# Two-layer transformer trunk with Strassen products, attention, pooling, gates and feed-forward

A Trainium2 kernel in Tile, and a series of changes to it. Each change is traced through the code, then its result is given.

The trunk keeps the residual x in SBUF and computes its large matrix products with a seven-product Strassen scheme, in which strassen walks ORDER and accumulates several kinds into one PSUM pair of banks. Each F32 operand of these products is split into a high and a low F32R part, and three matmuls per pair of tiles form one product. In mix, generators for attention, pooling and norms are advanced step by step through side(t), beside the Strassen products; ATT, POOL, HEADS, FORMS and the pairs (1, 2) and (4, 17) in mix give most of the steps. Temporary tiles share slots by tag, a tile takes its slot at its first write, and semaphores generated from the tile accesses order the engines. The wrappers in Engines keep the instructions of each engine in program order.

## The inputs

The reference program's inputs, by name, type and shape:

~~~text
x: float32 [1, 512, 1024]
ln_ffn1: float32 [2, 1024]
w_ffn1_gu: float32 [2, 1024, 5632]
w_ffn1_down: float32 [2, 2816, 1024]
ln_mix: float32 [2, 1024]
w_in: float32 [2, 1024, 3328]
pool_w: float32 [2, 4, 128, 128]
pool_scale: float32 [2, 512]
w_pool_branch: float32 [2, 512, 1024]
q_norm: float32 [2, 64]
k_norm: float32 [2, 64]
sinks: float32 [2, 8]
w_attn_branch: float32 [2, 512, 1024]
w_out: float32 [2, 1024, 1024]
ln_ffn2: float32 [2, 1024]
w_ffn2_gu: float32 [2, 1024, 5632]
w_ffn2_down: float32 [2, 2816, 1024]
~~~

## The kernel

This version passes the check below. Parts that the changes do not touch are left out, as marked.

~~~python
import math
from contextlib import ExitStack
import numpy as np
import concourse.bass as bass
import concourse.tile as tile
from concourse import mybir
from concourse._compat import with_exitstack
F32 = mybir.dt.float32
F32R = mybir.dt.float32r
BF16 = mybir.dt.bfloat16
I32 = mybir.dt.int32
AF = mybir.ActivationFunctionType
ALU = mybir.AluOpType
AX = mybir.AxisListType
PSUM = bass.MemoryType.PSUM
P = 128
L = 2
S = 512
D = 1024
KT = D // P
FF = 2816
HT = S // 2
ORDER = ("a11", "s1", "s2", "a12", "s3", "s4", "a22")
B11, T1, T2, T3, T4, B21, B22 = range(7)
TS = T2, T3, T4
AT = {"a11": 0, "s1": 1, "s2": 2, "a12": 0, "s3": 1, "s4": 2, "a22": 0}
OF = {"a11": B11, "s1": T1, "s2": T2, "a12": B21, "s3": T3, "s4": B22, "a22": T4}
NB = S // P
HQ = 8
HKV = 2
G = 4
HD = 64
ROT = 16
EPS = 1e-6
WIN = (2, 4, 8, 16)
CH = 1024
NEG = -1e30
TB = 6
RAW = 7
HI, LO = 4, 3
WARM = 20
START = 3
HEADS = ((-2, 0, 0), (1, 4, 4), (6, 10, 10), (10, 13, 13))
ATT = tuple(tuple(START + 3 * n + d for d in (0, 1, 2, 3, 4, 5, 6, 7, 9, 10, 11)) for n in range(8))
POOL = ((2, 3, 16, 18, 19), (9, 12, 20, 21, 22), (15, 18, 20, 23, 25), (20, 21, 22, 24, 26))
FORMS = dict(
    h_a11=23, l_a11=24, s1=24, h_s1=25, l_s1=26, s3=27, s2=28, h_s2=28, h_a12=28, l_s2=29, l_a12=30, h_s3=29,
    l_s3=30, h_s4=30, a22=31, l_s4=31, h_a22=32, l_a22=32,
)
C_ID = 0
C_LQ = C_ID + P
C_LT = C_LQ + P
C_COS = C_LT + P
C_SIN = C_COS + NB * ROT
C_WC = C_SIN + NB * ROT
C_N = C_WC + 4 * 16
def _consts():
# ... lines 58 to 68 left out
    c[:, C_SIN:C_SIN + NB * ROT] = ss.reshape(P, -1)
    for g, w in enumerate(WIN):
        t = np.arange(16)
        c[:, C_WC + g * 16:C_WC + (g + 1) * 16] = (w / np.minimum(t + 1, w))[None, :]
    return c
def groups(start):
    g = [(0, (384, 384)), (768, (512, 512)), (1792, (512, 512))]
    return g if start else [g[1], g[0], g[2]]
class InOrder:
    def __init__(self, tc, engine):
        self.tc, self.engine = tc, engine
    def __getattr__(self, name):
        call = getattr(self.engine, name)
        return lambda *args, **kw: self.tc.keep_in_program_order(call(*args, **kw))
class Parts:
    def __init__(self, parts):
        self.parts = parts
    def tile(self, *args, **kw):
        self.parts.append(self.parts.pop(0))
        return self.parts[-1]
class Engines:
    def __init__(self, tc):
        nc = tc.nc
        self.tensor, self.vector, self.scalar, self.gpsimd, self.sync = (
            InOrder(tc, e) for e in (nc.tensor, nc.vector, nc.scalar, nc.gpsimd, nc.sync)
        )
@with_exitstack
def trunk(ctx, tc, x0, xT, consts, vecs, rows, w_g4, w_g3, w_d8, w_d6, w_kv, w_uq, w_pool, w_gate, w_br, w_out, out):
    nc = Engines(tc)
    pool = lambda name, bufs, **kw: ctx.enter_context(tc.tile_pool(name=name, bufs=bufs, **kw))
# ... lines 99 to 101 left out
    cst = cp.tile([P, C_N], F32, name="cst")
    vec = cp.tile([P, L, 3 * KT + 4], F32, name="vec")
    row = cp.tile([P, L, 2 * HD + HQ], F32, name="row")
    ones = cp.tile([P, P], F32, name="ones")
    x = xp.tile([P, NB, D], F32, name="x")
    nc.scalar.dma_start(out=vec, in_=vecs)
    nc.gpsimd.memset(ones, 1.0)
    warm = cp.tile([P, 2 * P], BF16, name="warm_in")
    nc.vector.memset(warm, 0.0)
    with tc.tile_pool(name="pw", bufs=1, space=PSUM, reuse_waits="tile") as pw:
        cold = pw.tile([P, S], F32, name="cold")
        for _ in range(WARM):
            nc.tensor.matmul(cold[:, :2 * P], warm[:, :P], warm, start=True, stop=True)
    nc.scalar.activation(out=sp.tile([P, 1], F32, name="warm"), in_=ones[:, 0:1], func=AF.Silu)
    ident = cst[:, C_ID:C_ID + P]
    def bc(ap, n, where=1):
        return ap.unsqueeze(where).broadcast_to([*ap.shape[:where], n, *ap.shape[where:]])
    def temp(name, dt=F32):
        return tp.tile([P, S], dt, name=name, tag="t")
    def halves(t):
        return t.rearrange("p (i t) -> p i t", t=HT)
    unsettled, slow = [], []
    def settle():
        while unsettled:
            unsettled.pop(0)()
            tick()
    def tick(n=1):
        for _ in range(min(n, len(slow))):
            slow.pop(0)()
    def halve(hi, lo, src):
        nc.scalar.copy(out=hi, in_=src)
        unsettled.append(lambda: nc.vector.tensor_tensor(out=lo, in0=src, in1=hi.bitcast(F32), op=ALU.subtract))
# ... lines 134 to 142 left out
    class Weights:
# ... lines 144 to 177 left out
        def add(self, kind, n, src=None, more=None, of=None):
            c = dict(kind=kind, n=n, src=src, more=more, of=of, uses=2, raw=None)
            self.plan.append(c)
            if src is not None:
                self.loads.append(c)
            return c
        def block(self, w, sizes, order, start=False, between=(), moved=False):
            name, first = {}, len(self.loads)
            src = {"a11": ((0, 0), None), "s1": ((1, 0), (1, 1)), "s3": ((0, 0), (1, 0)), "a12": ((0, 1), None),
# ... lines 187 to 205 left out
        def fetch(self, c, issue=True):
            c["raw"] = rw.tile([P, CH], F32, name="raw")
# ... lines 208 to 210 left out
        def issue(self, c):
            nc.sync.dma_start(out=c["raw"][:, :c["n"]], in_=c["src"])
            if c["more"] is not None:
                nc.gpsimd.dma_start(out=c["raw"][:, :c["n"]], in_=c["more"], accum_op=ALU.add)
# ... lines 215 to 219 left out
        def add_up(self, upto):
            while self.summed < len(self.plan):
# ... lines 222 to 224 left out
                if c["of"] is not None:
# ... lines 226 to 228 left out
                    if a["of"] is None:
                        c["raw"] = self.sums.tile([P, CH], F32, name="sums")
# ... lines 231 to 240 left out
        def high(self, upto):
            while len(self.hi) < min(upto, self.summed):
                c = self.plan[len(self.hi)]
                self.hi.append(wh_.tile([P, CH], F32R, name="wh"))
                nc.scalar.copy(out=self.hi[-1][:, :c["n"]], in_=c["raw"][:, :c["n"]])
                c["uses"] -= 1
        def low(self, upto):
            while len(self.lo) < min(upto, len(self.hi)):
                i = len(self.lo)
                c, n = self.plan[i], self.plan[i]["n"]
                self.lo.append(wl_.tile([P, CH], F32R, name="wl"))
                nc.vector.tensor_tensor(
                    out=self.lo[-1][:, :n], in0=c["raw"][:, :n], in1=self.hi[i].bitcast(F32)[:, :n], op=ALU.subtract
                )
                c["uses"] -= 1
                tick(2)
                if "then" in c:
                    after, part = c["then"]
                    after["raw"] = c["raw"]
                    nc.gpsimd.dma_start(out=c["raw"][:, :n], in_=part, accum_op=ALU.add)
        def parts_of_first(self, k):
            c = self.plan[0]
            if k == 0:
                self.hi.append(wh_.tile([P, CH], F32R, name="wh"))
                self.lo.append(wl_.tile([P, CH], F32R, name="wl"))
# ... lines 266 to 276 left out
        def take(self, kind):
            c = self.at
            self.at += 1
            assert self.plan[c]["kind"] == kind and c < len(self.lo), (kind, self.plan[c]["kind"])
            return self.hi[c], self.lo[c]
    W = Weights()
    def term(pt, i, n, wh, wl, ah, al):
        nc.tensor.matmul(pt, wh, ah, start=i == 0, stop=False)
        nc.tensor.matmul(pt, wh, al, start=False, stop=False)
        nc.tensor.matmul(pt, wl, ah, start=False, stop=i == n - 1)
    def gemm(pt, terms, hooks={}):
        for i, t in enumerate(terms):
            if i in hooks:
                hooks[i]()
            term(pt, i, len(terms), *t)
    def pairs(w, acts, base=0):
        cols = [slice((base + k) * P, (base + k + 1) * P) for k in range(len(acts))]
        return [(w[0][:, c], w[1][:, c], *a) for c, a in zip(cols, acts)]
    def rsqrt_steps(y, v):
        t = sp.tile(list(v.shape), F32, name="rs_t%d" % math.prod(v.shape[1:]))
# ... lines 297 to 310 left out
    parts = [xp.tile([P, 2, NB], F32, name=f"part{i}") for i in range(2)]
    class Norm:
        def __init__(self, gain, mixer=False):
            self.gain, self.mixer = gain, mixer
            self.acc = None
# ... lines 316 to 318 left out
        def opened(self):
            if self.one is None:
                self.one = {i: [xl.tile([P, 4, HT], F32R, name="xg", tag=f"{t}{side}") for side in range(2)]
                            for i, t in ((B11, "b11"), (T1, "t1"))}
                self.two = [xl.tile([P, 2, 4, HT], F32R, name="xg2", tag=f"b2{side}") for side in range(2)]
                self.more, self.keep = {}, {}
        def place(self, side, i, j, dt=F32R):
            return xl.tile([P, S], dt, name="more", tag=f"more{side}{i}{j}")
        def slot(self, i, j):
            if (i, j) not in self.more:
                self.more[i, j] = [self.place(side, i, j) for side in range(2)]
            return self.more[i, j]
# ... lines 331 to 337 left out
        def of(self, i, k):
            return [t[:, k % 2 * HT:(k % 2 + 1) * HT] for t in self.both(i, k // 2)]
# ... lines 340 to 361 left out
        def b12(self, j):
            halve(*(t[:, 2 * j:2 * j + 2, :].rearrange("p k t -> p (k t)") for t in self.twelve), self.keep[1, j])
        def t1(self, j):
            d = temp("d")
            nc.vector.tensor_tensor(out=d, in0=self.keep[0, j], in1=self.keep[1, j], op=ALU.subtract)
            halve(*self.both(T1, j), d)
        def t3(self, j):
            self.keep[4, j] = t = self.place(1, 2, j, F32)
            nc.vector.tensor_tensor(out=t, in0=self.keep[2, j], in1=self.keep[1, j], op=ALU.subtract)
# ... lines 371 to 376 left out
        def t3_split(self, j):
            halve(*self.both(T3, j), self.keep[4, j])
        def t4(self, j):
# ... lines 380 to 383 left out
            halve(*self.both(T4, j), u)
        def first(self, j, src, scale):
            d = temp("d")[:, :HT]
            nc.vector.tensor_tensor(out=d, in0=src[:, :HT], in1=src[:, HT:], op=ALU.subtract)
            split(*self.of(T1, j), d, scale=scale)
# ... lines 389 to 420 left out
        def squares(self, d, b):
            nc.scalar.activation(
                out=temp("sq"), in_=x[:, b, d * S:(d + 1) * S], func=AF.Square, accum_out=self.part[:, d, b:b + 1]
            )
        def sums(self, acc=None, pt=None):
            v = sp.tile([P, NB], F32, name="rs_v")
# ... lines 427 to 435 left out
            self.rstd = xp.tile([P, NB], F32, name="rstd")
            self.nrstd = xp.tile([P, NB], F32, name="nrstd")
            slow.extend(rsqrt_steps(self.rstd, v))
            slow.append(lambda: nc.vector.tensor_scalar(
                out=self.nrstd, in0=self.rstd, scalar1=-1.0, scalar2=None, op0=ALU.mult
            ))
    order_ = [0, 1, 2]
    pend = []
    def due(bank=None):
        if pend:
            pend.pop(0)(bank)
    def left(nm):
        last = [(lambda bank, q=q: nm.feed(q, 0, bank)) for q in (2, 3)]
        step = lambda f: [(lambda bank, j=j: f(j)) for j in range(2)]
        if nm.mixer:
            pend.extend([lambda bank, j=j: [nm.b12(j), nm.t3(j)] for j in range(2)] + last + step(nm.t1) + step(nm.t2))
        else:
            pend.extend(step(nm.t3) + step(nm.t2) + last)
        pend.extend(step(nm.t3_split) + step(nm.t4))
    def feeds(nm, *banks):
        feed = lambda q, t, at: lambda: nm.feed(q, t, banks[at][:, 0, :])
        mid = {
            ("s3", 0, 1): feed(0, 0, 0), ("s3", 1, 1): feed(1, 0, 1), ("s4", 1, 0): feed(2, 1, 0),
            ("s4", 1, 1): feed(3, 1, 1), ("a22", 0, 1): feed(0, 1, 0), ("a22", 1, 0): feed(1, 1, 1),
        }
        if not nm.mixer:
            mid["a22", 1, 1] = lambda: [nm.t1(j) for j in range(2)]
        return mid
    def strassen(roles, order, n, sizes, operand, steps, mid={}):
        A, C, Dd = roles if len(roles) > 2 else (*roles, roles[1])
        bank = {"a11": A, "s2": A, "s3": A, "a22": A, "s1": C, "s4": C, "a12": Dd}
        for kind in order:
            pt, first = bank[kind], kind in ("a11", "s1", "a12") or kind == "s4" and C is Dd
            k0 = 0
            for c, kn in enumerate(sizes):
                wh, wl = (t[:, :kn * n].rearrange("p (k f) -> p k f", k=kn) for t in W.take(kind))
                for q in range(2):
                    for k in range(kn):
                        ah, al = operand(kind, k0 + k, q)
                        for j, (s, m) in enumerate(((ah, wh), (ah, wl), (al, wh))):
                            nc.tensor.matmul(
                                pt[:, q, :n], s, m[:, k, :], start=first and c == k == j == 0,
                                stop=c == len(sizes) - 1 and k == kn - 1 and j == 2, skip_group_check=True,
                            )
                        if (kind, c, q, k) in mid:
                            mid[kind, c, q, k]()
                    if (kind, c, q) in mid:
                        settle()
                        mid[kind, c, q]()
                k0 += kn
                if c < len(sizes) - 1:
                    W.prep()
            after = steps[kind](pt[:, :, :n])
            settle()
            W.prep()
            if after:
                after()
        roles.reverse()
        if len(roles) > 2:
            order_.reverse()
    def open_sums(pool):
# ... lines 497 to 502 left out
    class Down:
        def __init__(self, turn, op_of, f_of, aside_of, coef, nxt, last=False):
            f, ops, turns = {}, {}, []
            def high(name, src, n):
                ops[name] = op_of(name)
                hi, lo = (ops[name][:, i, :, :n] for i in range(2))
                nc.scalar.copy(out=hi, in_=src)
                ops[name, "low"] = lambda: nc.vector.tensor_tensor(
                    out=lo, in0=src, in1=hi.bitcast(F32), op=ALU.subtract
                )
            def low(name):
                ops.pop((name, "low"))()
# ... lines 515 to 540 left out
            def flush():
                if turns:
                    turned(*turns.pop(0))
            def down(n, final, roles, more={}):
                jn = n // P
                def add(t, d, c):
                    def go(pt):
                        y = x[:, 2 * t:2 * t + 2, d * S:(d + 1) * S]
                        nc.vector.scalar_tensor_tensor(out=y, in0=pt, scalar=c, in1=y, op0=ALU.mult, op1=ALU.add)
                    return go
                def whole(t, d, qs=range(2)):
                    if not final:
                        return
                    for q in qs:
                        b = 2 * t + q
                        if last:
                            nc.sync.dma_start(
                                out=out[b * P:(b + 1) * P, d * S:(d + 1) * S], in_=x[:, b, d * S:(d + 1) * S]
                            )
                        else:
                            nxt.squares(d, b)
                def aside():
                    t, d, c, pt, half = pend_x[0]
                    nc.scalar.activation(out=half, in_=pt, func=AF.Copy, scale=c)
                def gathered():
                    t, d, _, _, half = pend_x.pop(0)
                    nc.gpsimd.dma_start(out=x[:, 2 * t:2 * t + 2, d * S:(d + 1) * S], in_=half, accum_op=ALU.add)
                pend_x = []
                def a11(pt):
                    pend_x.append((0, 0, coef, pt, aside_of(0)))
                    return flush
                def s1(pt):
                    pend_x.append((1, 1, -coef, pt, aside_of(1)))
                    nc.vector.tensor_tensor(out=f["b"], in0=f["c"], in1=f["b"], op=ALU.subtract)
                def s2(pt):
                    add(1, 0, coef)(pt)
                def a12(pt):
                    add(0, 0, coef)(pt)
                    low("s4")
                    whole(0, 0)
                def s3(pt):
                    add(1, 1, -coef)(pt)
                    whole(1, 1)
                def s4(pt):
                    add(1, 0, coef)(pt)
                    whole(1, 0)
                    if final:
                        W.sums = None
                def a22(pt):
                    y = x[:, 0:2, S:2 * S]
                    for q in range(2):
                        nc.vector.scalar_tensor_tensor(
                            out=y[:, q, :], in0=pt[:, q, :], scalar=-coef, in1=y[:, q, :], op0=ALU.mult, op1=ALU.add
                        )
                        whole(0, 1, [q])
                mid = {
                    ("a11", 1, 0): lambda: low("s2"), ("s1", 0, 0): aside, ("s1", 0, 1): lambda: [low("a12"), gathered()],
                    ("s2", 0, 1): lambda: [high("s3", f["b"], n), aside()],
                    ("s2", 1, 0): lambda: [low("s3"), gathered()], ("a12", 0, 1): lambda: high("s4", f["c"], n),
                    ("s3", 0, 0): lambda: ops.pop("t4")(), ("s3", 1, 0): lambda: high("a22", f["a"], n),
                    ("s4", 0, 0): lambda: low("a22"),
                }
                mid.update(more)
                if final and not last:
                    mid.update(feeds(nxt, roles[2], turn))
                    left(nxt)
                strassen(
                    roles, ORDER, S, (2, jn - 2), lambda kind, k, q: [ops[kind][:, i, q, k * P:(k + 1) * P] for i in range(2)],
                    dict(a11=a11, s1=s1, s2=s2, a12=a12, s3=s3, s4=s4, a22=a22), mid,
                )
            self.turns, self.turned, self.flush, self.low, self.down = turns, turned, flush, low, down
    @with_exitstack
    def ffn(ctx, nm, nxt, last):
        op = ctx.enter_context(tc.tile_pool(name="op", bufs=1, reuse_waits="tile"))
        fp = ctx.enter_context(tc.tile_pool(name="fp", bufs=1, reuse_waits="tile"))
        ep = ctx.enter_context(tc.tile_pool(name="ep", bufs=1, reuse_waits="tile"))
        sums = ctx.enter_context(tc.tile_pool(name="sums", bufs=2, reuse_waits="tile"))
        pf = ctx.enter_context(tc.tile_pool(name="pf", bufs=1, space=PSUM, reuse_waits="tile"))
        three = [pf.tile([P, 2, S], F32, name=f"mm{i}") for i in range(3)]
        turn = pf.tile([P, 2, S], F32, name="pt")
        roles = [three[i] for i in order_]
        wide = lambda name: ep.tile([P, 2, S], F32, name=name)
        rs = lambda b: nm.rstd[:, b:b + 1]
        nrs = lambda b: nm.nrstd[:, b:b + 1]
        count = [0]
        dn = Down(
            turn, lambda name: op.tile([P, 2, 2, S], F32R, name="op", tag=f"op{AT[name]}"),
            lambda name: fp.tile([P, 2, S], F32, name="f" + name), lambda i: wide("pu"[i]), 0.5, nxt, last,
        )
        def block(n, i, order, mid):
            count[0] += 1
            r = wide(f"r{count[0] % 2}")[:, :, :n]
            tile_ = {}
            def a11(pt):
                nc.scalar.copy(out=r, in_=pt)
                if W.sums is None:
                    open_sums(sums)
                return dn.flush
            def s1(pt):
                tile_["p"] = wide("p")[:, :, :n]
                nc.scalar.copy(out=tile_["p"], in_=pt)
                if nm.rstd is None:
                    nm.sums()
            def s2(pt):
                tile_["u"] = wide("u")[:, :, :n]
                for q in range(2):
                    nc.scalar.copy(out=tile_["u"][:, q, :], in_=pt[:, q, :])
            def a12(pt):
                tick(len(slow))
                nc.vector.tensor_tensor(out=r, in0=r, in1=pt, op=ALU.add)
                for q in range(2):
                    nc.scalar.activation(out=r[:, q, :], in_=r[:, q, :], func=AF.Silu, scale=rs(q))
            def s3(pt):
                nc.vector.tensor_tensor(out=tile_["p"], in0=tile_["p"], in1=pt, op=ALU.add)
            def s4(pt):
                u, v = tile_["u"], tile_["p"]
                nc.vector.tensor_tensor(out=u, in0=u, in1=pt, op=ALU.add)
                for q in range(2):
                    nc.scalar.activation(out=u[:, q, :], in_=u[:, q, :], func=AF.Silu, scale=rs(q + 2))
                def rest():
                    for q in range(2):
                        nc.vector.scalar_tensor_tensor(
                            out=v[:, q, :], in0=v[:, q, :], scalar=nrs(q + 2), in1=u[:, q, :],
                            op0=ALU.mult, op1=ALU.mult,
                        )
                return rest
            def a22(pt):
                for q in range(2):
                    nc.vector.scalar_tensor_tensor(
                        out=r[:, q, :], in0=pt[:, q, :], scalar=nrs(q), in1=r[:, q, :], op0=ALU.mult, op1=ALU.mult
                    )
# ... lines 672 to 678 left out
        def plain(n, xt, acc, later):
            b12 = [sums.tile([P, 4 * HT], F32R, name="sums").rearrange("p (k t) -> p k t", k=4) for _ in range(2)]
# ... lines 681 to 692 left out
            ngain = sp.tile([P, 4], F32, name="ngain")
            nc.vector.tensor_scalar(out=ngain, in0=nm.gain[:, 0:4], scalar1=-1.0, scalar2=None, op0=ALU.mult)
            xgs = []
            def scaled(j):
                if j < 4:
# ... lines 698 to 700 left out
                    )
            def other(j):
                nm.others(j, part(j), xgs[j], ngain[:, j:j + 1])
                scaled(j + 1)
# ... lines 705 to 748 left out
        if nm is first:
            xt = [op.tile([P, 4, S], F32, name="op", tag=f"op{i}") for i in range(2)]
            acc = op.tile([P, S], F32, name="op", tag="op2")
# ... lines 752 to 775 left out
    def mix(ctx, l, nm, nxt):
        scope = lambda name, bufs=1: ctx.enter_context(tc.tile_pool(name=name, bufs=bufs, reuse_waits="tile"))
        up, mp, ap, zp, sums_ = scope("up"), scope("mp"), scope("ap"), scope("zp"), scope("sums", 2)
        banks = ExitStack()
        pm = banks.enter_context(tc.tile_pool(name="pm", bufs=1, space=PSUM, reuse_waits="tile"))
        three = [pm.tile([P, 2, S], F32, name=f"mm{i}") for i in range(3)]
        side_bank = [pm.tile([P, S], F32, name=n) for n in ("pt_tp", "pt_pv")]
# ... lines 783 to 787 left out
        z_tile = lambda name, tag: zp.tile([P, 2, S], F32, name=name, tag=tag)
        nm.twelve = [zp.tile([P, 4, HT], F32R, name="b12", tag=t) for t in ("u", "d")]
        rs = mp.tile([P, NB, HQ], F32, name="hrs")
        ssq = mp.tile([P, NB, HQ], F32, name="hss")
        qkv = mp.tile([P, 5, S], F32, name="qkv")
        kT = qkv[:, 2, :]
        kv = qkv[:, 0:2, :].rearrange("p i (b f) -> p (i b) f", b=2).rearrange("p b (g d) -> p b g d", g=4)
        step_v = mp.tile([P, NB - 1, HKV, HD], F32, name="step_v")
        us = up.tile([P, len(WIN), S], F32, name="us")
        qT, tiles, out = {}, {}, {}
        qs = lambda b: tiles["q"][:, b, :].rearrange("p (h d) -> p h d", h=HQ)
        nsink = sp.tile([P, HQ], F32, name="nsink")
        def window(g):
# ... lines 801 to 810 left out
            d = us[:, g, :]
            nc.vector.scalar_tensor_tensor(out=d, in0=cur, scalar=1.0 / w, in1=d, op0=ALU.mult, op1=ALU.subtract)
            yield
            dh, dl = temp("dh", F32R), temp("dl", F32R)
            nc.scalar.copy(out=dh, in_=d)
            yield
            nc.vector.tensor_tensor(out=dl, in0=d, in1=dh.bitcast(F32), op=ALU.subtract)
            yield
            pt = side_bank[0] if g < 3 else roles[2][:, 0, :]
            gemm(pt, [(*(t[:, g * P:(g + 1) * P] for t in tiles["w_pool"]), dh, dl)])
            r = us[:, g, :]
            nc.scalar.activation(out=r, in_=pt, func=AF.Copy, scale=vec[:, l, 3 * KT + g:3 * KT + g + 1])
            yield
        def forms(src):
            view = lambda k, t: src[:, 2 * k:2 * k + 2, t * HT:(t + 1) * HT]
            b11, b12, b21, b22 = view(0, 0), view(0, 1), view(1, 0), view(1, 1)
            at = dict(a11=b11, s2=b11, s3=b12, a12=b21, a22=b21, s4=b22)
            home = dict(a11=(0, 0), s1=(0, 1), s2=(1, 0), a12=(1, 1), s3=(2, 0), s4=(2, 1), a22=(0, 0))
            made = {}
            def high(kind):
                made[kind] = [nm.place(side, *home[kind]).rearrange("p (k t) -> p k t", k=2) for side in range(2)]
                nc.scalar.copy(out=made[kind][0], in_=at[kind])
            def low(kind):
                hi, lo = made[kind]
                nc.vector.tensor_tensor(out=lo, in0=at[kind], in1=hi.bitcast(F32), op=ALU.subtract)
            def s1():
                at["s1"] = mp.tile([P, S], F32, name="d", tag="praw").rearrange("p (k t) -> p k t", k=2)
                nc.vector.tensor_tensor(out=at["s1"], in0=b11, in1=b12, op=ALU.subtract)
            def s3():
                nc.vector.tensor_tensor(out=b12, in0=b22, in1=b12, op=ALU.subtract)
            def minus(t, other):
                nc.vector.scalar_tensor_tensor(out=t, in0=t, scalar=-1.0, in1=other, op0=ALU.mult, op1=ALU.subtract)
            steps = dict(s1=s1, s3=s3, s2=lambda: minus(b11, b12), a22=lambda: minus(b21, b11))
            for kind in ORDER:
                steps["h_" + kind] = lambda kind=kind: high(kind)
                steps["l_" + kind] = lambda kind=kind: low(kind)
            return made, steps
        def pool_weights():
            praw = mp.tile([P, S], F32, name="praw", tag="praw")
            nc.sync.dma_start(out=praw, in_=w_pool[l])
            yield
            t = xl.tile([P, 4, HT], F32R, name="w_pool", tag="b111").rearrange("p k t -> p (k t)")
            tiles["w_pool"] = [t[:, side * S:(side + 1) * S] for side in range(2)]
            split(*tiles["w_pool"], praw)
            yield
        def rotate(z, n, cos, sin):
            shape = [*z.shape[:-1], ROT]
            ra = sp.tile(shape, F32, name="ra", tag="ra")
            rb = sp.tile(shape, F32, name="rb", tag="rb")
# ... lines 860 to 863 left out
        def sums(z, out):
            sq = temp("hsq")[:, :math.prod(out.shape[1:]) * HD].rearrange("p (h d) -> p h d", d=HD)
            nc.scalar.activation(
                out=sq.rearrange("p (b h) d -> p b h d", b=z.shape[1]) if len(z.shape) == 4 else sq, in_=z,
# ... lines 868 to 873 left out
        def later_rms(r, s):
            nc.vector.tensor_scalar(out=s, in0=s, scalar1=1.0 / HD, scalar2=EPS, op0=ALU.mult, op1=ALU.add)
            slow.extend(rsqrt_steps(r, s))
        def keys():
            z, s = kv[:, :, 0:HKV, :], sp.tile([P, NB, HKV], F32, name="hsk")
            r = sp.tile([P, NB, HKV], F32, name="hrk")
            sums(z, s)
            later_rms(r, s)
            nc.vector.tensor_tensor(out=step_v, in0=kv[:, 1:, HKV:, :], in1=kv[:, :-1, HKV:, :], op=ALU.subtract)
            yield
            tick(len(slow))
            nc.vector.tensor_tensor(out=z, in0=z, in1=bc(r, HD, 3), op=ALU.mult)
            nc.vector.tensor_tensor(out=z, in0=z, in1=bc(bc(gains[1], HKV), NB), op=ALU.mult)
            rotate(z, HKV, *(
                bc(cst[:, c:c + NB * ROT].rearrange("p (b d) -> p b d", b=NB), HKV, 2) for c in (C_COS, C_SIN)
            ))
            yield
        def norms():
            for bs in ((0, 1), (2, 3)):
                for b in bs:
                    sums(qs(b), ssq[:, b, :])
                if bs[0]:
                    later_rms(rs, ssq)
                    slow.append(lambda: nc.vector.tensor_scalar(
                        out=rs, in0=rs, scalar1=HD ** -0.5, scalar2=None, op0=ALU.mult
                    ))
                yield
            tick(len(slow))
            yield
        def heads(i, b):
            z = temp("z").rearrange("p (h d) -> p h d", h=HQ)
            nc.vector.tensor_tensor(out=z, in0=qs(b), in1=bc(gains[0], HQ), op=ALU.mult)
            rotate(z, HQ, *(bc(cst[:, c + b * ROT:c + (b + 1) * ROT], HQ) for c in (C_COS, C_SIN)))
            yield
            pt = side_bank[0]
            for j in range(G):
                nc.tensor.transpose(
                    pt[:, j * P:(j + 1) * P], z[:, 2 * j:2 * j + 2, :].rearrange("p h d -> p (h d)"), ident
                )
            if i == 0:
                pk = side_bank[1]
                for n in range(NB):
                    nc.tensor.transpose(
                        pk[:, n * P:(n + 1) * P], kv[:, n, 0:2, :].rearrange("p h d -> p (h d)"), ident
                    )
            yield
            if i == 0:
                nc.scalar.copy(out=kT, in_=pk)
            qT[b] = qkv[:, 3 + i % 2, :].rearrange("p (j t) -> p j t", j=G)
            nc.scalar.copy(out=qT[b], in_=pt.rearrange("p (j t) -> p j t", j=G))
            yield
        def attend(b, jp):
# ... lines 926 to 936 left out
            s = sp.tile([P, G, P], F32, name="s")
# ... lines 938 to 946 left out
            m = sp.tile([P, G], F32, name="m")
            nc.vector.tensor_reduce(out=m, in_=s, axis=AX.X, op=ALU.max)
            scale = rs[:, b, :].rearrange("p (j h) -> p h j", h=HKV)
            nm_ = sp.tile([P, G], F32, name="nm")
# ... lines 951 to 954 left out
            es = sp.tile([P, G], F32, name="es")
            nc.vector.tensor_tensor(out=four(es), in0=four(nm_), in1=four(sinks)[:, :, js], op=ALU.add)
            yield
            den = sp.tile([P, G], F32, name="den")
            for j in range(G):
                nc.scalar.activation(
                    out=s[:, j, :], in_=s[:, j, :], func=AF.Exp, bias=nm_[:, j:j + 1],
                    scale=scale[:, j // 2, 2 * jp + j % 2:2 * jp + j % 2 + 1], accum_out=den[:, j:j + 1],
                )
            nc.scalar.activation(out=es, in_=es, func=AF.Exp)
# ... lines 965 to 970 left out
            yield
            pt = side_bank[0]
            for j in range(G):
                nc.tensor.transpose(pt[:, j * P:(j + 1) * P], s[:, j, :], ident)
            pt = pt.rearrange("p (j t) -> p j t", j=G)
            p0 = temp("p0").rearrange("p (j t) -> p j t", j=G)
            yield
            nc.scalar.copy(out=p0, in_=pt)
            yield
            p1 = temp("p1").rearrange("p (j t) -> p j t", j=G)
            nc.vector.tensor_tensor(out=p1, in0=p0, in1=bc(cst[:, C_LT:C_LT + P], G), op=ALU.mult)
            yield
            pv = side_bank[1]
            pairs_of = lambda t, h: t[:, 2 * h:2 * h + 2, :].rearrange("p j t -> p (j t)")
            if b:
                for h, pr in enumerate(group):
                    nc.tensor.matmul(pv[pr, :2 * P], kv[:, b - 1, 2 + h, :], pairs_of(p0, h), start=True, stop=False)
            for h, pr in enumerate(group):
                v = kv[:, 0, 2 + h, :] if b == 0 else step_v[:, b - 1, h, :]
                nc.tensor.matmul(pv[pr, :2 * P], v, pairs_of(p1, h), start=b == 0, stop=True)
            yield
            if "ah" not in out:
                out.update((t, ap.tile([P, 4, S], F32R, name=t, tag=t)) for t in ("ah", "al"))
            o = pv[:, :2 * P].rearrange("p (j t) -> p j t", j=2)
            nc.scalar.copy(out=out["ah"][:, js, sl], in_=o)
            yield
            nc.vector.tensor_tensor(
                out=out["al"][:, js, sl], in0=o, in1=out["ah"][:, js, sl].bitcast(F32), op=ALU.subtract
            )
            yield
        key_, norm_, weigh = keys(), norms(), pool_weights()
        turn_of = (0, 2, 3, 1)
        work = [norm_, weigh, *(heads(i, b) for i, b in enumerate(turn_of)),
                *(attend(turn_of[n // HKV], n % HKV) for n in range(NB * HKV)), *(window(g) for g in range(len(WIN)))]
        beside = {}
        for g, at in zip(work, [(1, 2), (4, 17), *HEADS, *ATT, *POOL]):
            for t in at:
                beside.setdefault(t, []).append(lambda g=g: next(g))
        pooled, steps_ = forms(us)
        for k, t in FORMS.items():
            beside.setdefault(t, []).append(steps_[k])
        def side(t):
            for f in beside.pop(t, ()):
                f()
        operand = lambda kind, k, q: [t[:, q * P:(q + 1) * P] for t in nm.of(OF[kind], k)]
        def scaled(t, src, of):
            for q in range(2):
                nc.scalar.activation(out=t[:, q, :], in_=src[:, q, :], func=AF.Copy, scale=of(q))
        def add(t, p, q):
            nc.vector.tensor_tensor(out=t, in0=p, in1=q, op=ALU.add)
        def turned_u(src, half):
            for q in range(2):
                pt = side_bank[q]
                for g in range(4):
                    nc.tensor.transpose(pt[:, g * P:(g + 1) * P], src[:, q, g * P:(g + 1) * P], ident)
                at = half * HT + q * P
                nc.scalar.copy(out=us[:, :, at:at + P], in_=pt.rearrange("p (g t) -> p g t", g=4))
        def keys_values():
            _, C, Dd = roles
# ... lines 1030 to 1059 left out
        def queries():
            t = {}
            def a11(pt):
                tiles["q"] = ap.tile([P, 4, S], F32, name="q", tag="al")
# ... lines 1064 to 1067 left out
            def s1(pt):
                t["p"] = z_tile("up", "r")
                nc.scalar.copy(out=t["p"], in_=pt)
            def s2(pt):
                nc.scalar.copy(out=t["u"], in_=pt)
            def a12(pt):
                add(t["r"], t["r"], pt)
                scaled(t["r"], t["r"], rsb)
            def s3(pt):
                add(t["p"], t["p"], pt)
                scaled(t["p"], t["p"], lambda q: nrs(q + 2))
            def s4(pt):
                add(t["u"], t["u"], pt)
                scaled(t["u"], t["u"], lambda q: rsb(q + 2))
            def a22(pt):
                t["d"] = z_tile("ud", "p")
                scaled(t["d"], pt, nrs)
                return lambda: side(-1)
# ... lines 1086 to 1094 left out
        def gates(i, pair, left_over):
            t = {}
            def tile_of(k):
# ... lines 1098 to 1101 left out
                full = xl.tile(shape, F32, name="z" + k, tag=tag)[:, :4, :]
                return full.rearrange("p (q a) t -> p q (a t)", q=2)
            def a11(pt):
                t["r"] = tile_of("r")
                nc.scalar.copy(out=t["r"], in_=pt)
            def s1(pt):
                t["p"] = tile_of("p")
                nc.scalar.copy(out=t["p"], in_=pt)
            def s2(pt):
                t["u"] = tile_of("u")
                add(t["u"], t["p"], pt)
            def a12(pt):
                add(t["r"], t["r"], pt)
            def s3(pt):
                add(t["p"], t["p"], pt)
            def s4(pt):
                add(t["u"], t["u"], pt)
            def a22(pt):
                t["d"] = tile_of("d")
                nc.scalar.copy(out=t["d"], in_=pt)
# ... lines 1122 to 1130 left out
        def sigmoid(t, of):
            for q in range(2):
                nc.scalar.activation(out=t[:, q, :], in_=t[:, q, :], func=AF.Sigmoid, scale=of(q))
        def branch(i, t, pt, acts, w, between):
            for c in range(2):
                for q in range(2):
                    for k in range(2):
                        ah, al = (a[:, (2 * t + q) * P:(2 * t + q + 1) * P] for a in acts[2 * c + k])
                        cols = slice(k * S, (k + 1) * S)
                        for j, (s, m) in enumerate(((ah, w[c][0]), (ah, w[c][1]), (al, w[c][0]))):
                            nc.tensor.matmul(
                                pt[:, q, :], s, m[:, cols], start=c == k == j == 0, stop=c == k == 1 and j == 2,
                                skip_group_check=True,
                            )
                if c == 0:
                    between()
        left_over = queries()
        pair = roles[:2]
        z = []
        for i in range(2):
            z.append(gates(i, pair, left_over if i == 0 else None))
        of = dict(r=rsb, u=lambda q: rsb(q + 2), p=lambda q: nrs(q + 2), d=nrs)
        todo = [(0, "r"), (1, "u"), (0, "u"), (1, "r"), (0, "p"), (0, "d"), (1, "p"), (1, "d")]
        def opened(n):
            for _ in range(n):
                i, k = todo.pop(0)
                sigmoid(z[i][k], of[k])
        spare = {}
        def aside(kind):
            if not spare:
                both = xl.tile([P, 8, HT], F32, name="va", tag="b21")
                flat = lambda t: t.rearrange("p (q a) t -> p q (a t)", q=2)
                spare.update(a11=flat(both[:, :4, :]), s1=flat(both[:, 4:, :]))
                spare["s2"] = flat(xl.tile([P, 4, HT], F32, name="vb", tag="b111"))
            return spare[kind]
        HOME = dict(a12=(0, "r", "a11"), s3=(1, "u", "s1"), s4=(0, "u", "s2"), a22=(1, "r", None))
        later = []
        def gated(n, kind):
            def go(pt):
                if kind in ("a11", "s1", "s2"):
                    nc.scalar.copy(out=aside(kind), in_=pt)
                    side(29 + n)
                    opened(kind == "s2")
                    return
                i, k, other = HOME[kind]
                y = z[i][k]
                def times(pt):
                    if i:
                        nc.vector.scalar_tensor_tensor(out=y, in0=pt, scalar=-1.0, in1=y, op0=ALU.mult, op1=ALU.mult)
                    else:
                        nc.vector.tensor_tensor(out=y, in0=pt, in1=y, op=ALU.mult)
                if other:
                    add(aside(other), aside(other), pt)
                    later.append(lambda: times(aside(other)))
                else:
                    later.pop(0)()
                    times(pt)
                side(29 + n)
                if kind != "a12":
                    later.pop(0)() if other else None
                opened(1)
            return go
        mid = {("a11", 0, 0): lambda: side(28)}
        strassen(
            [pair[0], pair[1], roles[2]], ORDER, S, (2,),
            lambda kind, k, q: [t[:, k, q * P:(q + 1) * P] for t in pooled[kind]],
            {kind: gated(n, kind) for n, kind in enumerate(ORDER)}, mid,
        )
        assert not beside, beside
        banks.close()
        order_.reverse()
        pf = ctx.enter_context(tc.tile_pool(name="pf", bufs=1, space=PSUM, reuse_waits="tile"))
        three = [pf.tile([P, 2, S], F32, name=f"mm{i}") for i in range(3)]
        turn = pf.tile([P, 2, S], F32, name="pt")
        roles = [three[i] for i in order_]
        place = {"a11": ("qkv", mp), "s1": ("b21", xl), "s2": ("ah", ap), "a12": ("qkv", mp), "s3": ("al", ap),
                 "s4": ("ah", ap), "a22": ("qkv", mp)}
        def op_of(name):
            tag, pool_ = place[name]
            flat = pool_.tile([P, 5 if tag == "qkv" else 4, S], F32R, name="op", tag=tag)[:, :4, :]
            return flat.rearrange("p (i q) n -> p i q n", i=2)
        spare = up.tile([P, 4, S], F32, name="aside", tag="us")
        dn = Down(
            turn, op_of, lambda name: z_tile("f" + name, dict(b="p", a="d", c="u")[name]),
            lambda i: spare[:, 2 * i:2 * i + 2, :], 1.0, nxt,
        )
# ... lines 1217 to 1239 left out
    def begin(xt):
# ... lines 1241 to 1261 left out
        rows_left = list(range(NB))
        def later():
            b = rows_left.pop(0)
            nc.sync.dma_start(out=x[:, b, :], in_=x0[b * P:(b + 1) * P, :])
# ... lines 1266 to 1319 left out
_ORDER = ["x0", "xT", "consts", "vecs", "rows", "w_g4", "w_g3", "w_d8", "w_d6", "w_kv", "w_uq", "w_pool", "w_gate", "w_br", "w_out"]
def kernel(**inputs):
# ... lines 1322 to 1325 left out
    args = [
        nc.dram_tensor(f"in_{n}", arrays[n].shape, mybir.dt.from_np(arrays[n].dtype), kind="ExternalInput").ap()
        for n in _ORDER
    ]
    out = nc.dram_tensor("out_x", (S, D), F32, kind="ExternalOutput").ap()
# ... lines 1331 to 1335 left out
~~~

## The check

Each version is built for the chip and then run in the instruction-level simulator with its race detector on. The run must end, and the outputs must be finite and agree with the reference within bounds. A version can fail by a data race (a PSUM bank conflict among them), a semaphore race, a deadlock, NaN or inf, wrong values, a read of memory that it has not written, or a refusal by the build. The simulator fills memory that was never written with NaN and refuses most reads of bytes that still belong to an earlier tile. Tile gives a tile its slot at its first write; tiles of one tag take their slots in the order in which the code first writes them, while other ready work may be reordered; a deadlock over slots is found when the kernel is built.

## Change 1, to the kernel above

This one passes the check and is taken as given; a later change starts from it.

~~~diff
--- before.py
+++ after.py
@@ -834,7 +834,7 @@
                 hi, lo = made[kind]
                 nc.vector.tensor_tensor(out=lo, in0=at[kind], in1=hi.bitcast(F32), op=ALU.subtract)
             def s1():
-                at["s1"] = mp.tile([P, S], F32, name="d", tag="praw").rearrange("p (k t) -> p k t", k=2)
+                at["s1"] = temp("d").rearrange("p (k t) -> p k t", k=2)
                 nc.vector.tensor_tensor(out=at["s1"], in0=b11, in1=b12, op=ALU.subtract)
             def s3():
                 nc.vector.tensor_tensor(out=b12, in0=b22, in1=b12, op=ALU.subtract)
~~~

## Change 2, to the kernel above

This one passes the check and is taken as given; a later change starts from it.

~~~diff
--- before.py
+++ after.py
@@ -461,7 +461,7 @@
         if not nm.mixer:
             mid["a22", 1, 1] = lambda: [nm.t1(j) for j in range(2)]
         return mid
-    def strassen(roles, order, n, sizes, operand, steps, mid={}):
+    def strassen(roles, order, n, sizes, operand, steps, mid={}, apart=None):
         A, C, Dd = roles if len(roles) > 2 else (*roles, roles[1])
         bank = {"a11": A, "s2": A, "s3": A, "a22": A, "s1": C, "s4": C, "a12": Dd}
         for kind in order:
~~~

## Change 3, to the kernel above

~~~diff
--- before.py
+++ after.py
@@ -991,13 +991,14 @@
             yield
             if "ah" not in out:
                 out.update((t, ap.tile([P, 4, S], F32R, name=t, tag=t)) for t in ("ah", "al"))
-            o = pv[:, :2 * P].rearrange("p (j t) -> p j t", j=2)
-            nc.scalar.copy(out=out["ah"][:, js, sl], in_=o)
+            o = side_bank[1].rearrange("p (j t) -> p j t", j=4)
+            nc.scalar.copy(out=out["ah"][:, :, sl], in_=o)
             yield
             nc.vector.tensor_tensor(
-                out=out["al"][:, js, sl], in0=o, in1=out["ah"][:, js, sl].bitcast(F32), op=ALU.subtract
-            )
-            yield
+                out=out["al"][:, :, sl], in0=o, in1=out["ah"][:, :, sl].bitcast(F32), op=ALU.subtract
+            )
+            yield
+        first_of = {}
         key_, norm_, weigh = keys(), norms(), pool_weights()
         turn_of = (0, 2, 3, 1)
         work = [norm_, weigh, *(heads(i, b) for i, b in enumerate(turn_of)),
@@ -1170,7 +1171,7 @@
                 if kind in ("a11", "s1", "s2"):
                     nc.scalar.copy(out=aside(kind), in_=pt)
                     side(29 + n)
-                    opened(kind == "s2")
+                    opened(kind == "s1")
                     return
                 i, k, other = HOME[kind]
                 y = z[i][k]
~~~

The end of attend copies all four column groups of side_bank[1] into out["ah"] and out["al"] instead of two, an empty first_of is added, and one sigmoid moves from s2 to s1. Two things are to be checked: whether side_bank[1] holds both jp results of block b, in order, at each such copy, and whether z[0]["r"] gets its sigmoid before times reads it.

`pv = side_bank[1]` still receives the value products, and both matmul lines address `pv[pr, :2 * P]`, columns 0 to 255 of 512. `work` runs `attend(turn_of[n // HKV], n % HKV)`, so jp 0 and jp 1 of one block follow each other, three steps apart in `ATT`. One step after its products, jp 0 copies all four groups into `out["ah"][:, :, sl]`. Then jp 1's first matmul into columns 0 to 255 has `start=True`, and the Trainium skill's PSUM page states that such a matmul overwrites its output.

The copy of jp 1 writes all four groups again. Groups 0 and 1 now hold jp 1; groups 2 and 3 come from columns 256 to 511, which hold what earlier writes left there, and no value product of either jp. The jp 0 results are lost from `ah` and `al` in every block.

The sigmoid holds: `s1` pops `(0, "r")`, while its `times` is appended at a12 and called at s3. `first_of` stays empty. The attention result is wrong, and with it the output.

Verdict: it gives wrong values.

Result: the version gave wrong values.

~~~text
output 0 (1, 512, 1024): relative error 7.770e-01 (under 2e-2 is asked for); farthest at (0, 106, 55): -4.873003959655762 for 1.0247868299484253
~~~

## Change 4, on top of change 2

This one passes the check and is taken as given; a later change starts from it.

~~~diff
--- before.py
+++ after.py
@@ -41,7 +41,7 @@
 WARM = 20
 START = 3
 HEADS = ((-2, 0, 0), (1, 4, 4), (6, 10, 10), (10, 13, 13))
-ATT = tuple(tuple(START + 3 * n + d for d in (0, 1, 2, 3, 4, 5, 6, 7, 9, 10, 11)) for n in range(8))
+ATT = tuple(tuple(START + 3 * n + d for d in (0, 1, 2, 3, 4, 5, 6, 7, 9, 10, 11)[:11 if n % 2 else 8]) for n in range(8))
 POOL = ((2, 3, 16, 18, 19), (9, 12, 20, 21, 22), (15, 18, 20, 23, 25), (20, 21, 22, 24, 26))
 FORMS = dict(
     h_a11=23, l_a11=24, s1=24, h_s1=25, l_s1=26, s3=27, s2=28, h_s2=28, h_a12=28, l_s2=29, l_a12=30, h_s3=29,
@@ -470,11 +470,13 @@
             for c, kn in enumerate(sizes):
                 wh, wl = (t[:, :kn * n].rearrange("p (k f) -> p k f", k=kn) for t in W.take(kind))
                 for q in range(2):
+                    other = apart is not None and kind == "a22" and q == 1
+                    to, new = (apart, True) if other else (pt, first)
                     for k in range(kn):
                         ah, al = operand(kind, k0 + k, q)
                         for j, (s, m) in enumerate(((ah, wh), (ah, wl), (al, wh))):
                             nc.tensor.matmul(
-                                pt[:, q, :n], s, m[:, k, :], start=first and c == k == j == 0,
+                                to[:, q, :n], s, m[:, k, :], start=new and c == k == j == 0,
                                 stop=c == len(sizes) - 1 and k == kn - 1 and j == 2, skip_group_check=True,
                             )
                         if (kind, c, q, k) in mid:
@@ -580,19 +582,31 @@
                     whole(0, 0)
                 def s3(pt):
                     add(1, 1, -coef)(pt)
+                    if ends:
+                        minus(1, pt[:, 1, :])
                     whole(1, 1)
                 def s4(pt):
                     add(1, 0, coef)(pt)
                     whole(1, 0)
                     if final:
                         W.sums = None
+                def minus(q, src, cols=slice(0, S)):
+                    y = x[:, q, S:2 * S][:, cols]
+                    nc.vector.scalar_tensor_tensor(out=y, in0=src, scalar=-coef, in1=y, op0=ALU.mult, op1=ALU.add)
                 def a22(pt):
-                    y = x[:, 0:2, S:2 * S]
-                    for q in range(2):
-                        nc.vector.scalar_tensor_tensor(
-                            out=y[:, q, :], in0=pt[:, q, :], scalar=-coef, in1=y[:, q, :], op0=ALU.mult, op1=ALU.add
-                        )
-                        whole(0, 1, [q])
+                    if not ends:
+                        for q in range(2):
+                            minus(q, pt[:, q, :])
+                            whole(0, 1, [q])
+                        return
+                    for i, queue in enumerate((nc.scalar, nc.sync)):
+                        cols = slice(i * HT, (i + 1) * HT)
+                        minus(1, roles[2][:, 1, cols], cols)
+                        queue.dma_start(out=out[P:2 * P, S:2 * S][:, cols], in_=x[:, 1, S:2 * S][:, cols])
+                def upper():
+                    minus(0, roles[0][:, 0, :])
+                    whole(0, 1, [0])
+                ends = final and last
                 mid = {
                     ("a11", 1, 0): lambda: low("s2"), ("s1", 0, 0): aside, ("s1", 0, 1): lambda: [low("a12"), gathered()],
                     ("s2", 0, 1): lambda: [high("s3", f["b"], n), aside()],
@@ -604,9 +618,11 @@
                 if final and not last:
                     mid.update(feeds(nxt, roles[2], turn))
                     left(nxt)
+                if ends:
+                    mid["a22", 1, 0] = upper
                 strassen(
                     roles, ORDER, S, (2, jn - 2), lambda kind, k, q: [ops[kind][:, i, q, k * P:(k + 1) * P] for i in range(2)],
-                    dict(a11=a11, s1=s1, s2=s2, a12=a12, s3=s3, s4=s4, a22=a22), mid,
+                    dict(a11=a11, s1=s1, s2=s2, a12=a12, s3=s3, s4=s4, a22=a22), mid, roles[2] if ends else None,
                 )
             self.turns, self.turned, self.flush, self.low, self.down = turns, turned, flush, low, down
     @with_exitstack
@@ -979,25 +995,29 @@
             yield
             p1 = temp("p1").rearrange("p (j t) -> p j t", j=G)
             nc.vector.tensor_tensor(out=p1, in0=p0, in1=bc(cst[:, C_LT:C_LT + P], G), op=ALU.mult)
-            yield
-            pv = side_bank[1]
+            if jp == 0:
+                first_of[b] = p0, p1
+            yield
+            pv = side_bank[1].rearrange("p (i t) -> p i t", i=2)
             pairs_of = lambda t, h: t[:, 2 * h:2 * h + 2, :].rearrange("p j t -> p (j t)")
-            if b:
+            for i, (a0, a1) in enumerate((first_of.pop(b), (p0, p1))):
+                if b:
+                    for h, pr in enumerate(group):
+                        nc.tensor.matmul(pv[pr, i, :], kv[:, b - 1, 2 + h, :], pairs_of(a0, h), start=True, stop=False)
                 for h, pr in enumerate(group):
-                    nc.tensor.matmul(pv[pr, :2 * P], kv[:, b - 1, 2 + h, :], pairs_of(p0, h), start=True, stop=False)
-            for h, pr in enumerate(group):
-                v = kv[:, 0, 2 + h, :] if b == 0 else step_v[:, b - 1, h, :]
-                nc.tensor.matmul(pv[pr, :2 * P], v, pairs_of(p1, h), start=b == 0, stop=True)
+                    v = kv[:, 0, 2 + h, :] if b == 0 else step_v[:, b - 1, h, :]
+                    nc.tensor.matmul(pv[pr, i, :], v, pairs_of(a1, h), start=b == 0, stop=True)
             yield
             if "ah" not in out:
                 out.update((t, ap.tile([P, 4, S], F32R, name=t, tag=t)) for t in ("ah", "al"))
-            o = pv[:, :2 * P].rearrange("p (j t) -> p j t", j=2)
-            nc.scalar.copy(out=out["ah"][:, js, sl], in_=o)
+            o = side_bank[1].rearrange("p (j t) -> p j t", j=4)
+            nc.scalar.copy(out=out["ah"][:, :, sl], in_=o)
             yield
             nc.vector.tensor_tensor(
-                out=out["al"][:, js, sl], in0=o, in1=out["ah"][:, js, sl].bitcast(F32), op=ALU.subtract
-            )
-            yield
+                out=out["al"][:, :, sl], in0=o, in1=out["ah"][:, :, sl].bitcast(F32), op=ALU.subtract
+            )
+            yield
+        first_of = {}
         key_, norm_, weigh = keys(), norms(), pool_weights()
         turn_of = (0, 2, 3, 1)
         work = [norm_, weigh, *(heads(i, b) for i, b in enumerate(turn_of)),
@@ -1170,7 +1190,7 @@
                 if kind in ("a11", "s1", "s2"):
                     nc.scalar.copy(out=aside(kind), in_=pt)
                     side(29 + n)
-                    opened(kind == "s2")
+                    opened(kind == "s1")
                     return
                 i, k, other = HOME[kind]
                 y = z[i][k]
~~~

## Change 5, on top of change 1

This one passes the check and is taken as given; a later change starts from it.

~~~diff
--- before.py
+++ after.py
@@ -846,7 +846,7 @@
                 steps["l_" + kind] = lambda kind=kind: low(kind)
             return made, steps
         def pool_weights():
-            praw = mp.tile([P, S], F32, name="praw", tag="praw")
+            praw = mp.tile([P, S], F32, name="praw")
             nc.sync.dma_start(out=praw, in_=w_pool[l])
             yield
             t = xl.tile([P, 4, HT], F32R, name="w_pool", tag="b111").rearrange("p k t -> p (k t)")
@@ -1164,31 +1164,24 @@
                 spare["s2"] = flat(xl.tile([P, 4, HT], F32, name="vb", tag="b111"))
             return spare[kind]
         HOME = dict(a12=(0, "r", "a11"), s3=(1, "u", "s1"), s4=(0, "u", "s2"), a22=(1, "r", None))
-        later = []
         def gated(n, kind):
             def go(pt):
                 if kind in ("a11", "s1", "s2"):
                     nc.scalar.copy(out=aside(kind), in_=pt)
                     side(29 + n)
-                    opened(kind == "s2")
+                    opened(1)
                     return
                 i, k, other = HOME[kind]
                 y = z[i][k]
-                def times(pt):
-                    if i:
-                        nc.vector.scalar_tensor_tensor(out=y, in0=pt, scalar=-1.0, in1=y, op0=ALU.mult, op1=ALU.mult)
-                    else:
-                        nc.vector.tensor_tensor(out=y, in0=pt, in1=y, op=ALU.mult)
                 if other:
                     add(aside(other), aside(other), pt)
-                    later.append(lambda: times(aside(other)))
+                    pt = aside(other)
+                side(29 + n)
+                if i:
+                    nc.vector.scalar_tensor_tensor(out=y, in0=pt, scalar=-1.0, in1=y, op0=ALU.mult, op1=ALU.mult)
                 else:
-                    later.pop(0)()
-                    times(pt)
-                side(29 + n)
-                if kind != "a12":
-                    later.pop(0)() if other else None
-                opened(1)
+                    nc.vector.tensor_tensor(out=y, in0=pt, in1=y, op=ALU.mult)
+                opened(kind != "s4")
             return go
         mid = {("a11", 0, 0): lambda: side(28)}
         strassen(
~~~

## Change 6, on top of change 5

~~~diff
--- before.py
+++ after.py
@@ -834,7 +834,7 @@
                 hi, lo = made[kind]
                 nc.vector.tensor_tensor(out=lo, in0=at[kind], in1=hi.bitcast(F32), op=ALU.subtract)
             def s1():
-                at["s1"] = temp("d").rearrange("p (k t) -> p k t", k=2)
+                at["s1"] = mp.tile([P, S], F32, name="d", tag="praw").rearrange("p (k t) -> p k t", k=2)
                 nc.vector.tensor_tensor(out=at["s1"], in0=b11, in1=b12, op=ALU.subtract)
             def s3():
                 nc.vector.tensor_tensor(out=b12, in0=b22, in1=b12, op=ALU.subtract)
@@ -846,7 +846,7 @@
                 steps["l_" + kind] = lambda kind=kind: low(kind)
             return made, steps
         def pool_weights():
-            praw = mp.tile([P, S], F32, name="praw")
+            praw = mp.tile([P, S], F32, name="praw", tag="praw")
             nc.sync.dma_start(out=praw, in_=w_pool[l])
             yield
             t = xl.tile([P, 4, HT], F32R, name="w_pool", tag="b111").rearrange("p k t -> p (k t)")
@@ -1164,6 +1164,7 @@
                 spare["s2"] = flat(xl.tile([P, 4, HT], F32, name="vb", tag="b111"))
             return spare[kind]
         HOME = dict(a12=(0, "r", "a11"), s3=(1, "u", "s1"), s4=(0, "u", "s2"), a22=(1, "r", None))
+        later = []
         def gated(n, kind):
             def go(pt):
                 if kind in ("a11", "s1", "s2"):
~~~

The tile d in s1() returns to mp under tag="praw", praw in pool_weights names that tag again, and an empty list later is defined before gated. Two things are to be checked: whether d is first written to the shared slot only after split has read praw, and whether the products in gated are unaffected by the list later.

`scope("mp")` gives each tag one slot, and `praw` and `d` are both `[P, S]` F32 tiles of tag "praw", 2,048 bytes per partition. `weigh` loads `praw` at step 4 and runs `split(*tiles["w_pool"], praw)` at step 17. `s1` stands at step 24 in `FORMS`; its subtraction is the first write of `d` and waits until all accesses of `praw` are finished. Those were issued at steps 4 and 17, ahead of that write, so none of them is queued behind it. `d` then keeps the slot until `h_s1` at 25 and `l_s1` at 26 have read it.

`later = []` only binds a name. In the version it starts from, `gated` neither appends to such a list nor pops from one; `go` issues each product itself. The `opened` calls at a11, s1, s2 and a12 take `(0, "r")`, `(1, "u")`, `(0, "u")` and `(1, "r")` from `todo`. The products at a12, s3, s4 and a22 read those four tiles in that order, each after its sigmoid. The list changes no instruction.

Verdict: it passes the check.

Result: the version passed the check.

## Change 7, on top of change 4

~~~diff
--- before.py
+++ after.py
@@ -582,31 +582,19 @@
                     whole(0, 0)
                 def s3(pt):
                     add(1, 1, -coef)(pt)
-                    if ends:
-                        minus(1, pt[:, 1, :])
                     whole(1, 1)
                 def s4(pt):
                     add(1, 0, coef)(pt)
                     whole(1, 0)
                     if final:
                         W.sums = None
-                def minus(q, src, cols=slice(0, S)):
-                    y = x[:, q, S:2 * S][:, cols]
-                    nc.vector.scalar_tensor_tensor(out=y, in0=src, scalar=-coef, in1=y, op0=ALU.mult, op1=ALU.add)
                 def a22(pt):
-                    if not ends:
-                        for q in range(2):
-                            minus(q, pt[:, q, :])
-                            whole(0, 1, [q])
-                        return
-                    for i, queue in enumerate((nc.scalar, nc.sync)):
-                        cols = slice(i * HT, (i + 1) * HT)
-                        minus(1, roles[2][:, 1, cols], cols)
-                        queue.dma_start(out=out[P:2 * P, S:2 * S][:, cols], in_=x[:, 1, S:2 * S][:, cols])
-                def upper():
-                    minus(0, roles[0][:, 0, :])
-                    whole(0, 1, [0])
-                ends = final and last
+                    y = x[:, 0:2, S:2 * S]
+                    for q in range(2):
+                        nc.vector.scalar_tensor_tensor(
+                            out=y[:, q, :], in0=pt[:, q, :], scalar=-coef, in1=y[:, q, :], op0=ALU.mult, op1=ALU.add
+                        )
+                        whole(0, 1, [q])
                 mid = {
                     ("a11", 1, 0): lambda: low("s2"), ("s1", 0, 0): aside, ("s1", 0, 1): lambda: [low("a12"), gathered()],
                     ("s2", 0, 1): lambda: [high("s3", f["b"], n), aside()],
@@ -618,11 +606,9 @@
                 if final and not last:
                     mid.update(feeds(nxt, roles[2], turn))
                     left(nxt)
-                if ends:
-                    mid["a22", 1, 0] = upper
                 strassen(
                     roles, ORDER, S, (2, jn - 2), lambda kind, k, q: [ops[kind][:, i, q, k * P:(k + 1) * P] for i in range(2)],
-                    dict(a11=a11, s1=s1, s2=s2, a12=a12, s3=s3, s4=s4, a22=a22), mid, roles[2] if ends else None,
+                    dict(a11=a11, s1=s1, s2=s2, a12=a12, s3=s3, s4=s4, a22=a22), mid,
                 )
             self.turns, self.turned, self.flush, self.low, self.down = turns, turned, flush, low, down
     @with_exitstack
~~~

The function down returns to a single a22 that updates both halves from pt, and passes no bank to strassen, whose apart parameter stays. Two things are to be checked: whether with apart at None all a22 matmuls accumulate into pt, so that x[:, 0:2, S:2 * S] gets the whole sum, and whether nothing left in down depends on ends, minus or upper.

The call in `down` now ends with `mid`, so `apart` is None, `other` is False for each kind and q, and `(to, new)` is `(pt, first)`. `bank` maps a11, s2, s3 and a22 to A, and among these `first` is true only for a11. Each q of A is 512 F32 columns, one 2 KiB bank, so `start` is set once per bank. The Trainium skill's PSUM page states that later matmuls without that flag add where the written bit is set. After a22 both halves hold a11 + s2 + s3 + a22.

`a22(pt)` adds `-coef` times each half into `x[:, 0:2, S:2 * S]`, once per q. Besides `whole(1, 1)`, `s3` runs only `add(1, 1, -coef)`, which updates `x[:, 2:4, S:2 * S]`, so no product enters block 1 twice.

`ends` was read in s3, in a22, for the `mid` entry and in the call, and all four places go with its definition. `minus` was called from s3, a22 and `upper`, and `upper` only through `mid`. `whole(0, 1, [q])` follows the update of its own q, whose result it reads.

Verdict: it passes the check.

Result: the version passed the check.
